# A change to a kernel

A Trainium2 kernel in raw Bass. Each change is traced through the code before it is run; then its result is given, and at the end why.

## The inputs

From the reference program:

~~~python
D_MODEL = 1024
BATCH = 1
SEQ = 256
DEPTH = 1
CHUNK = 64
Q_BLOCK = 128
SSM_WIDTH = D_MODEL // 2
SSM_GROUP = 16
SSM_GROUPS = SSM_WIDTH // SSM_GROUP
SSM_STATE = 64
ATT_HEADS = 4
ATT_SUB_DIM = 64
ATT_V_DIM = 2 * ATT_SUB_DIM
ATT_QK_WIDTH = ATT_HEADS * 2 * ATT_SUB_DIM
ATT_V_WIDTH = ATT_HEADS * ATT_V_DIM
IN_WIDTH = SSM_WIDTH + 2 * ATT_QK_WIDTH + ATT_V_WIDTH + 2 * D_MODEL
N_EXPERTS = 32
TOP_K = 4
D_EXPERT = D_MODEL
SWIGLU_ALPHA = 1.702
SWIGLU_LIMIT = 7.0
MOE_BLOCK = 256
RMS_EPS = 1e-6
kernel_name = "hybrid_s5_diffattn_moe_block"
~~~

The reference program's inputs, by name, type and shape:

~~~text
x: float32 [1, 256, 1024]
norm1_g: float32 [1, 1024]
w_in: float32 [1, 1024, 4096]
b_gate: float32 [1, 2048]
ssm_a_re: float32 [1, 32, 64]
ssm_a_im: float32 [1, 32, 64]
ssm_log_dt: float32 [1, 32]
ssm_b_re: float32 [1, 32, 64, 16]
ssm_b_im: float32 [1, 32, 64, 16]
ssm_c_re: float32 [1, 32, 16, 64]
ssm_c_im: float32 [1, 32, 16, 64]
ssm_d: float32 [1, 512]
ssm_w_glu: float32 [1, 512, 512]
ssm_b_glu: float32 [1, 512]
q_norm_g: float32 [1, 64]
k_norm_g: float32 [1, 64]
lambda_q1: float32 [1, 64]
lambda_k1: float32 [1, 64]
lambda_q2: float32 [1, 64]
lambda_k2: float32 [1, 64]
subln_g: float32 [1, 128]
w_proj_ssm: float32 [1, 512, 1024]
w_proj_att: float32 [1, 512, 1024]
w_out: float32 [1, 1024, 1024]
norm2_g: float32 [1, 1024]
w_router: float32 [1, 1024, 32]
b_router: float32 [1, 32]
w_up: float32 [1, 32, 1024, 2048]
b_up: float32 [1, 32, 2048]
w_down: float32 [1, 32, 1024, 1024]
b_down: float32 [1, 32, 1024]
~~~

## The kernel

This version passes the check below. Parts that the changes do not touch are left out, as marked.

~~~python
import math
from contextlib import ExitStack
import concourse.bass as bass
from concourse import mybir
ALU = mybir.AluOpType
ACT = mybir.ActivationFunctionType
F32 = mybir.dt.float32
I32 = mybir.dt.int32
U32 = mybir.dt.uint32
AX = mybir.AxisListType.X
P = 128
D = 1024
TOK = 256
TT = TOK // P
KT = D // P
G, PS, H = 32, 64, 16
GG = G // 2
S = G * H
# ... lines 19 to 23 left out
CHUNK = 64
E, TOPK = 32, 4
SLOTS = 64
EXTRA = TOK * TOPK // (SLOTS + 1)
TURN = E // 2
ALPHA, LIMIT, EPS = 1.702, 7.0, 1e-6
LAMBDA_INIT = 0.8 - 0.6 * math.exp(0.0)
BIG = 1e30
ROUND = 1.5 * 2.0 ** 23
TWO_PI_1 = 6.28125
TWO_PI_2 = 0.0019350051879882812
TWO_PI_3 = 2 * math.pi - TWO_PI_1 - TWO_PI_2
PIECE = 256
# ... lines 37 to 50 stand in the diff
        KB = 256
        arena = ctx.enter_context(nc.sbuf_tensor("arena", [P, 207 * KB], F32))
        u_dram = nc.dram_tensor("u_scratch", (TOK, S), F32, kind="Internal").ap()
        table_dram = nc.dram_tensor("table_scratch", (P, 3), I32, kind="Internal").ap()
# ... lines 55 to 65 left out
        UT, DT = KT // 2, KT // 4
# ... lines 67 to 72 left out
        dn_w = [[at(kb, 4, D) for kb in (64, 80)], [at(kb, 4, D) for kb in (176, 120)]]
# ... lines 74 to 88 left out
        wg = at(68, 4, 4, P)
        u_tm = at(92, TT, S)
        S_sb = at(92, 4, 2, P)
        hx = at(96, TT, D)
# ... lines 93 to 98 left out
        xT = at(84, KT, TOK)
        diag = at(194, TT, P)
# ... lines 101 to 108 left out
        yg = at(160, 4, TOK)
# ... lines 110 to 116 left out
        prob = at(188, 2, 2 * TOK)
# ... lines 118 to 127 left out
        yT = at(196, 4, TOK)
        ident = at(200, P)
        ones = at(200.5, P)
# ... lines 131 to 167 left out
        warm = sm(288, 1)
# ... lines 169 to 191 left out
        actT = at(142, 4, 2, SLOTS)
        actT_last = at(144, 4, 2, SLOTS)
        y_s = at(142, 4 * P)
        selw = at(146, TT, P)
        swT = at(147, TT, P)
        swT_last = at(148, TT, P)
# ... lines 198 to 207 left out
        rank = at(149, TT, E)
# ... lines 209 to 212 left out
        before = at(204.5, E)
# ... lines 214 to 221 left out
        B = [ctx.enter_context(nc.psum_tensor(f"bank{i}", [P, 512], F32)) for i in range(8)]
# ... lines 223 to 228 left out
        dn_in = [[ctx.enter_context(nc.semaphore(f"dn{i}_in_{parity}")) for i in range(DT)]
# ... lines 230 to 234 left out
        def halves(i):
# ... lines 236 to 275 left out
        def _(sp):
# ... lines 277 to 404 left out
            for odd in (1, 3):
# ... lines 406 to 418 left out
                if odd == 1:
# ... lines 420 to 422 left out
                    load_row(up_w[1][0][:, 0], 3, 1).then_inc(s["ahead_in"], 16)
# ... lines 424 to 433 left out
            fourth_last = sp.value_load(table_row[0:1, 2:3], min_val=E - 4, max_val=E + EXTRA - 3)
# ... lines 435 to 459 left out
            for r, arrived in enumerate((s["up_tail"], up_in[1][1])):
                sp.dma_start(up_w[1][1][:, r], w_up[bass.ds(last, 1), 2 * P:4 * P, :]
                             .rearrange("o (p r) (h n) -> r p (o h) n", r=2, h=2)[r]).then_inc(arrived, 16)
            sp.wait_ge(s["dn_used"], DT * last_b - 2 * DT + 1)
            load_dn(last_b, last, 1, 0)
            sp.wait_ge(s["dn_used"], DT * last_b - 2 * DT + 2)
            for half, arrived in enumerate((s["dn_tail"], dn_in[1][1])):
# ... lines 467 to 476 stand in the diff
            steps = [0]
            def link(ins):
# ... lines 479 to 490 stand in the diff
            link(pool.affine_select(out=ltri, in_=ltri, compare_op=ALU.is_gt, fill=0.0, base=0,
                                    pattern=[[1, P]], channel_multiplier=-1))
            for half in range(2):
                lo = 64 * half
                for row in range(2):
                    q0, k0 = P * row, P * row + CHUNK
                    pool.affine_select(out=tq[lo:lo + 64, q0:q0 + CHUNK], in_=tq[lo:lo + 64, q0:q0 + CHUNK],
                                       compare_op=ALU.not_equal, fill=1.0, base=-row,
                                       pattern=[[0, CHUNK]], channel_multiplier=1)
                    last = pool.affine_select(out=tk[lo:lo + 64, k0:k0 + CHUNK],
                                              in_=tk[lo:lo + 64, k0:k0 + CHUNK],
                                              compare_op=ALU.not_equal, fill=-BIG, base=-row,
                                              pattern=[[0, CHUNK]], channel_multiplier=1)
                link(last)
            pool.iota(iota, pattern=[[1, 5 * SLOTS]], base=1, channel_multiplier=0,
                      allow_small_or_imprecise_dtypes=True)
            link(pool.iota(iop, pattern=[[0, 1]], base=-E, channel_multiplier=1,
# ... lines 508 to 513 left out
            pool.wait_ge(s["xT"], 4)
            pool.wait_ge(s["x_rs"], 3)
            for t in range(TT):
                for half in range(2):
                    o = (slice(None), slice(4 * half, 4 * half + 4), slice(P * t, P * t + P))
                    pool.tensor_tensor(xnT[o], xT[o],
                                       x_scale[:, P * t:P * t + P].unsqueeze(1).to_broadcast([P, 4, P]), ALU.mult)\
                        .then_inc(s["xn"], 1)
            pool.wait_ge(s["xn"], 4)
            pool.wait_ge(s["u_sb"], 2)
            pool.dma_start(u_dram.rearrange("(t p) n -> p t n", p=P), u_tm).then_inc(s["dram_out"], 16)
            pool.wait_ge(s["dram_out"], 16)
            for j in range(4):
                pool.dma_start(uc[32 * j:32 * j + 32],
                               u_dram[:, P * j:P * j + P].rearrange("(c s) n -> c s n", s=L))\
                    .then_inc(s["u_back"], 16)
            pool.wait_ge(s["win_t"], 1)
            pool.memset(MM, 0.0).then_inc(s["m_zero"], 1)
            pool.wait_ge(s["m_zero"], 1)
            for t, lo in ((0, 64), (1, 0)):
                pool.tensor_copy(qz[lo:lo + 64, t], tq[lo:lo + 64].unsqueeze(1).to_broadcast([64, HEADS, TOK]))
                pool.tensor_copy(kz[lo:lo + 64, t], tk[lo:lo + 64].unsqueeze(1).to_broadcast([64, HEADS, TOK]))\
                    .then_inc(s["kz_fill"], 1)
                pool.wait_ge(s["kz_fill"], t + 1)
            pool.wait_ge(s["yg"], 3)
# ... lines 539 to 553 left out
            pool.dma_start(table_dram, table_i[:, 0:3]).then_inc(s["dram_out"], 16)
            pool.wait_ge(s["dram_out"], 32)
# ... lines 556 to 558 left out
        def _(pe):
# ... lines 560 to 564 left out
            def transposes(jobs):
                for dst, src in jobs:
                    last = pe.transpose(dst, src, ident[0:src.shape[0], 0:src.shape[0]])
                return last
# ... lines 569 to 577 stand in the diff
                pe.wait_ge(x_in[t], 16)
                for half in range(2):
                    transposes([(B[2 * t + half][:, P * k:P * k + P],
                                 hx[:, t, P * (4 * half + k):P * (4 * half + k) + P]) for k in range(4)])\
                        .then_inc(s["xT_ps"], 1)
            turn_x(0)
            def z_piece(i, tokens, bank, t):
                piece_arrived(i)
                for k in range(4):
                    last = pe.matmul(B[bank][:, :], tokens[:, 4 * (i % 2) + k, P * t:P * t + P],
                                     halves(i)[:, k, :], start=(i % 2 == 0 and k == 0),
# ... lines 589 to 592 left out
            pe.wait_ge(s["xT"], 1)
            pe.wait_ge(s["first_in"], 16)
            for k in range(4):
                if k == 2:
                    piece_arrived(0)
                pe.matmul(B[0][:, :], xT[:, k, 0:P], halves(0)[:, k, :], start=(k == 0), stop=False)
            pe.wait_ge(s["aT_in"], 1)
            transposes([(B[4][:, GG * i:GG * i + GG], natA[0:GG, i, :]) for i in range(4)])\
                .then_inc(s["aT_ps"], 1)
            turn_x(1)
            pe.wait_ge(s["xT"], 3)
            z_piece(0, xT, 1, 1)
            pe.wait_ge(s["diag"], 1)
            pe.matmul(B[7][:, 0:TOK], ones, diag.rearrange("p t n -> p (t n)"), start=True, stop=True)\
                .then_inc(s["scale_ps"], 1)
            pe.wait_ge(s["xT"], 4)
            z_piece(1, xT, 0, 0)
            pe.wait_ge(s["c_in"], 64)
            for ri in range(2):
                transposes([(B[5 + ri][:, P * i:P * i + P], c_sb[:, ri, i].rearrange("p d n -> p (d n)"))
                            for i in range(4)]).then_inc(s["cT_ps"], 1)
            z_piece(1, xT, 1, 1)
            pe.wait_ge(s["xn"], 4)
            for i in range(2, 8):
                if i == 4:
                    pe.wait_ge(s["cT"], 1)
                for t in range(TT):
                    z_piece(i, xnT, 2 * (i // 2) + t, t)
            def gate_tile(n):
                i = 8 + n // 2
                piece_arrived(i)
                if n < 2:
                    pe.wait_ge(s["u_sb"], n + 1)
                else:
                    pe.wait_ge(s["gate_sb"], n - 1)
# ... lines 628 to 630 left out
                last.then_inc(s["gate_ps"] if n % 2 == 0 else piece_used, 1)
            for n in (0, 1):
                gate_tile(n)
            pe.wait_ge(s["win_t"], 1)
# ... lines 635 to 683 left out
            def chunk_outputs():
                pe.wait_ge(s["m_in"], 16 * L * 4)
                pe.wait_ge(s["s_prev"], 2)
                for slot in range(4):
                    def o(q):
                        return B[6 + slot // 2][32 * q:32 * q + 32, 256 * (slot % 2):256 * (slot % 2) + 256]
                    for n, (prev, cc) in enumerate(((Spr, CR), (Spi, CI))):
                        for q in range(4):
                            i = 4 * slot + q
                            pe.matmul(o(q), prev[:, i, :], cc[:, i, :, H:H + P], start=(n == 0), stop=False,
                                      skip_group_check=True, tile_position=(0, 32 * q))
# ... lines 695 to 841 left out
            def counts():
                for u in range(TT):
                    last = pe.matmul(B[7][:, 0:E], ones, R1[:, E * u:E * u + E], start=(u == 0), stop=(u == 1),
                                     skip_group_check=True)
                last.then_inc(s["rk_ps"], 1)
            for t in range(TT):
                for i in range(21, PIECES):
# ... lines 849 to 852 left out
                    if t == 1 and c >= 2:
                        for half in range(2):
# ... lines 855 to 860 left out
                            if c == 3:
                                last.then_inc(s["out_ps"], 1)
# ... lines 863 to 872 left out
                    if c % 2 == 1:
                        last.then_inc(s["out_ps"], 1)
# ... lines 875 to 880 left out
            def gather_first(t, columns=range(2)):
                pe.wait_ge(s["sel"], t + 1)
                for j in columns:
# ... lines 884 to 887 left out
                    if t == TT - 1:
                        last.then_inc(s["first_rows"], 1)
            def turn_first(j):
                pe.wait_ge(s["row_right"] if j else s["row_left"], 1)
                transposes([(B[2 + j][:, P * r:P * r + P], xrow[:, P * (2 * j + r):P * (2 * j + r) + P])
                            for r in range(2)]).then_inc(s["xg_ps"], 1)
            def dense():
                pe.matmul(B[5][:, 0:256], ident, hx[:, 0, 0:256], start=True, stop=True, skip_group_check=True)
# ... lines 896 to 902 left out
            def gather(nth):
                pe.wait_ge(s["sel"], nth + 1)
                for t in range(TT):
                    for n in range(2):
                        last = pe.matmul(B[2][64 * n:64 * n + 64, :], selg[:, t, :],
                                         hx[:, t, 512 * n:512 * n + 512], start=(t == 0), stop=(t == TT - 1),
                                         skip_group_check=True)
                last.then_inc(s["xr_ps"], 1)
            def turn_rows(nth):
# ... lines 912 to 925 stand in the diff
                    .then_inc(s["swt_ps"], 1)
            def turn_weights():
                pe.wait_ge(s["gw"], 1)
                transposes([(B[4][0:2 * E, P * t:P * t + P], gw[:, t].rearrange("p n e -> p (n e)")) for t in range(TT)]).then_inc(s["gT_ps"], 1)
            def weighted_biases():
                pe.wait_ge(s["gT"], 1)
                pe.wait_ge(s["bd_in"], 32)
                for t in range(TT):
# ... lines 934 to 939 stand in the diff
                pe.wait_ge(s["xg"], 1 if first else b + 2)
                order = ORDER_0 if first else ORDER_LAST if last_block or next_to_last else ORDER
                for j in order:
                    if first and j == 1:
                        pe.wait_ge(s["xg"], 2)
                    if last_block and j == order[-1]:
                        pass
                    elif j < SHARED:
                        if not (ahead and j == 0):
                            pe.wait_ge(up_in[parity][j], 16 * b + 16)
                    else:
                        if ahead and j == SHARED:
                            pe.wait_ge(s["ahead_in"], 16 * (6 if b == 1 else 11))
                        pe.wait_ge(up_in[parity][j], 8 * b + (8 if parity else 16))
                    by_row = [(r, n) for r in range(2) for n in range(2)]
                    by_bank = [(r, n) for n in range(2) for r in range(2)]
                    rows = [[up_w[parity][j][:, r, q // 2, 512 * (q % 2):512 * (q % 2) + 512] for q in range(4)]
# ... lines 957 to 959 left out
                    if last_block and j == order[-1]:
                        by_bank = by_row
                        pe.wait_ge(s["up_tail"], 16)
                    for r, n in (by_bank if j == order[-1] else by_row):
                        if last_block and j == order[-1] and (r, n) == (1, 0):
                            pe.wait_ge(up_in[parity][j], 16 * b + 16)
                        for h in range(2):
                            last = pe.matmul(B[n][64 * h:64 * h + 64, :], xg[:, 2 * j + r, :],
                                             rows[r][2 * h + n],
                                             start=False, stop=(j == order[-1] and r == 1),
                                             skip_group_check=True)
                        if first and j == 0 and (r, n) == by_row[1]:
                            last.then_inc(s["row_used"], 1)
                        if j == order[-1] and (r, n) == (1, 0):
                            last.then_inc(s["up_half"], 1)
                    last.then_inc(s["up_used"], 1)
                    if last_block and j == order[1]:
                        pe.wait_ge(s["ysb"], b)
                        turn_selection(b)
                if last_block:
                    scatter(tokens=(0,))
                elif not first:
                    pe.wait_ge(s["ysb"], b)
                    if opening:
# ... lines 984 to 989 stand in the diff
                    gather(b + 2)
                pe.wait_ge(s["act"], b + 1)
                pe.wait_ge(s["swT"], b + 1)
                transposes([(B[3][:, P * j:P * j + P], act_s[:, P * j:P * j + P]) for j in range(4)])\
                    .then_inc(s["aT2_ps"], 1)
                if last_block:
                    scatter(tokens=(1,))
                if not last_block:
                    pe.wait_ge(s["glu_sb"], 2 * b + 2)
                    if not first:
# ... lines 1000 to 1009 stand in the diff
                                         dn_w[parity][k // 4][:, k % 4, 512 * n:512 * n + 512],
# ... lines 1011 to 1016 stand in the diff
            gather_first(1)
            counts()
            turn_first(0)
# ... lines 1020 to 1022 left out
            fourth_last = pe.value_load(table_row[0:1, 2:3], min_val=E - 4, max_val=E + EXTRA - 3)
            last_b = fourth_last + 3
            expert_block(1, 1, ahead=True, opening=True)
            expert_block(2, 0)
            expert_block(3, 1, ahead=True)
            expert_block(4, 0, biased=True)
            with pe.Fori(5, last_b - 2, 2) as b:
                expert_block(b, 1)
                expert_block(b + 1, 0)
# ... lines 1032 to 1039 stand in the diff
                .then_inc(s["dt_in"], 16)
            act.dma_start(g1_rows[0:KT, :], a["norm1_g"][0].rearrange("(k p) -> k p", p=P)).then_inc(s["g1_in"], 16)
# ... lines 1042 to 1048 stand in the diff
            for t in range(TT):
                act.wait_ge(x_in[t], 16)
                act.activation(x_junk[:, t, :], hx[:, t, :], ACT.Square, accum_out=xs[:, t:t + 1])\
# ... lines 1052 to 1058 stand in the diff
            act.activation(x_scale, B[7][:, 0:TOK], ACT.Copy).then_inc(s["x_rs"], 1)
            act.activation(tr[:, 3, :], tr[:, 2, :], ACT.Sin)
            act.activation(tr[:, 4, :], tr[:, 1, :], ACT.Sin).then_inc(s["sincos"], 1)
# ... lines 1062 to 1068 stand in the diff
                act.wait_ge(s["cp_zero"], 1)
                for t in range(2):
                    o = slice(64 * t, 64 * t + 64)
                    act.activation(padded[o, :, t, :], dense[o].rearrange("p g e h -> p g (e h)"), ACT.Copy)
            def norm_squares(n, dst):
                act.wait_ge(piece_used, 4 + 2 * n)
                for t in range(TT):
                    act.activation(dst[:, t, :], B[2 + 2 * n + t][:, :], ACT.Square)\
                        .then_inc(s["q_sq"], 1)
# ... lines 1078 to 1081 left out
            act.wait_ge(s["qk_var"], 1)
            act.activation(qv, qv, ACT.Sqrt).then_inc(s["qk_rs"], 1)
            act.wait_ge(piece_used, 8)
            for t in range(TT):
                act.activation(v_tm[:, t, :], B[6 + t][:, :], ACT.Copy).then_inc(s["v_sb"], 1)
            act.wait_ge(s["vec_in"], 16 * 10)
            def gate(n):
                if n % 2 == 0:
                    act.wait_ge(s["gate_ps"], n // 2 + 1)
                else:
                    act.wait_ge(piece_used, 9 + n // 2)
                act.activation(gates[:, n, :], B[n % 2][:, 0:TOK],
                               ACT.Sigmoid, bias=bgate[:, n:n + 1]).then_inc(s["gate_sb"], 1)
            for n in range(2):
                gate(n)
            for f in range(8):
                act.wait_ge(s["wT_ps"], f + 1)
                act.activation(WIN_M[:, 2 * f:2 * f + 2].rearrange("p a b c -> p (a b c)"),
                               B[4 + f % 4][:, :], ACT.Copy).then_inc(s["wT_sb"], 1)
            act.wait_ge(s["u_back"], 64)
            act.activation(uc2.rearrange("p r s h -> p s r h"), uc.rearrange("p s (r h) -> p s r h", h=H),
                           ACT.Copy).then_inc(s["u_turn"], 1)
            for f in range(2):
                act.wait_ge(s["kk_ps"], f + 1)
                act.activation(KK[:, 2 * f:2 * f + 2].rearrange("p a b c -> p (a b c)"),
                               B[4 + f][:, :], ACT.Copy).then_inc(s["kk_sb"], 1)
            for m in range(2):
                act.wait_ge(s["U_ps"], m + 1)
                act.activation(U[:, 4 * m:4 * m + 4].rearrange("p a b c -> p (a b c)"),
                               B[6 + m][:, :], ACT.Copy).then_inc(s["U_sb"], 1)
            gate(2)
            for m in range(2):
                act.wait_ge(s["st_ps"], m + 1)
                act.activation(S_sb[:, 2 * m:2 * m + 2].rearrange("p a b c -> p (a b c)"),
                               B[6 + m][:, :], ACT.Copy).then_inc(s["st_sb"], 1)
            gate(3)
            def chunk_outputs():
                for m in range(2):
                    act.wait_ge(s["y_ps"], m + 1)
                    for i in range(2):
                        act.activation(Y_sb[:, :, 2 * m + i].rearrange("p t g h -> p g t h"),
                                       B[6 + m][:, 256 * i:256 * i + 256]
                                       .rearrange("p (g t h) -> p g t h", g=2, h=H),
                                       ACT.Copy).then_inc(s["y_sb"], 1)
# ... lines 1126 to 1140 left out
            def turned(u):
# ... lines 1142 to 1194 left out
            def h_square(t, half):
                act.wait_ge(s["h"], 2 * t + half + 1)
                if t + half > 0:
                    act.wait_ge(s["x_sq"], 2 + 2 * t + half)
                act.activation(h_junk, hx[:, t, 512 * half:512 * half + 512],
                               ACT.Square, accum_out=xs2[:, t, half:half + 1]).then_inc(s["x_sq"], 1)
            def h_turned(t, half):
# ... lines 1202 to 1204 left out
                act.activation(hT[:, 4 * half:4 * half + 4, :],
                               B[4 + half][:, :].rearrange("p (k n) -> p k n", k=4),
                               ACT.Copy).then_inc(s["hT"], 1)
# ... lines 1208 to 1217 left out
            for quarter, total in enumerate((xs2[:, 1, 1:2], xs_right)):
                act.wait_ge(s["h"], 4 + quarter)
                act.wait_ge(s["x_sq"], 5 + quarter)
                act.activation(h_junk[:, 0:256], hx[:, 1, 512 + 256 * quarter:768 + 256 * quarter],
                               ACT.Square, accum_out=total).then_inc(s["x_sq"], 1)
                act.wait_ge(s["hT_ps"], 4 + quarter)
                act.activation(hT[:, 4 + 2 * quarter:6 + 2 * quarter, :],
                               B[1 if quarter else 5][:, 0:256].rearrange("p (k n) -> p k n", k=2),
                               ACT.Copy).then_inc(s["hT"], 1)
            h_scale(1)
            act.wait_ge(s["first_rows"], 1)
            act.activation(xrow.rearrange("q (j r p) -> q j r p", j=2, r=2)[:, 0],
                           B[2][:, 0:256].rearrange("q (p r) -> q r p", r=2), ACT.Copy).then_inc(s["row_left"], 1)
# ... lines 1231 to 1234 left out
            def gathered_rows(nth):
                act.wait_ge(s["xr_ps"], nth - 1)
                act.activation(xrow.rearrange("q (j r p) -> q j r p", j=2, r=2),
                               B[2][:, :].rearrange("q (j p r) -> q j r p", j=2, r=2), ACT.Copy).then_inc(s["xrow"], 1)
            def selection_turned(b, home):
                act.wait_ge(s["swt_ps"], b + 1)
                act.activation(home.rearrange("p a b -> p (a b)"), B[3][:, 0:2 * P], ACT.Copy).then_inc(s["swT"], 1)
            def expert_block(b, last_block=False):
                if last_block:
                    selection_turned(b, swT_last)
                for n in range(2):
                    act.wait_ge(s["glu_sb"], 2 * b + n + 1)
                    act.activation(part(sig_t, n), part(glu_t, n), ACT.Sigmoid, scale=ALPHA).then_inc(s["sig"], 1)
                if not last_block:
                    selection_turned(b, swT)
                    gathered_rows(b + 2)
# ... lines 1251 to 1258 stand in the diff
            fourth_last = act.value_load(table_row[0:1, 2:3], min_val=E - 4, max_val=E + EXTRA - 3)
            last_b = fourth_last + 3
# ... lines 1261 to 1266 stand in the diff
            def link(ins):
                steps[0] += 1
                ins.then_inc(s["dve_step"], 1)
                dve.wait_ge(s["dve_step"], steps[0])
            TTo, TS, STT = dve.tensor_tensor, dve.tensor_scalar, dve.scalar_tensor_tensor
            def turned(t, half):
                dve.wait_ge(s["xT_ps"], 2 * t + half + 2)
                TTo(xT[:, 4 * half:4 * half + 4, P * t:P * t + P],
                    B[2 * t + half][:, :].rearrange("p (k n) -> p k n", k=4),
                    g1[:, 4 * half:4 * half + 4].unsqueeze(2).to_broadcast([P, 4, P]), ALU.mult)\
                    .then_inc(s["xT"], 1)
            def x_variance(t):
                x_rms = xs[:, t:t + 1]
                dve.wait_ge(s["x_sq"], t + 1)
                link(TS(x_rms, x_rms, 1.0 / D, EPS, ALU.mult, ALU.add))
                dve.reciprocal(x_rms, x_rms).then_inc(s["x_var"], 1)
            dve.wait_ge(s["xT_ps"], 1)
            link(dve.tensor_copy(g1, B[7][:, 0:KT]))
            for half in range(2):
                turned(0, half)
            dve.wait_ge(s["dt"], 1)
            dve.wait_ge(s["a_in"], 32)
# ... lines 1289 to 1292 left out
            last.then_inc(s["aT_in"], 1)
            x_variance(0)
            for half in range(2):
                turned(1, half)
            x_variance(1)
            dve.wait_ge(s["x_rs"], 2)
            for t in range(TT):
                last = TS(diag[:, t, :], ident, xr[:, t:t + 1], None, ALU.mult)
            last.then_inc(s["diag"], 1)
            dve.wait_ge(s["aT_ps"], 1)
            link(dve.tensor_copy(pa.rearrange("p a b -> p (a b)"), B[4][:, 0:4 * GG]))
            kk, r, rc = tr[:, 0, :], tr[:, 1, :], tr[:, 2, :]
            sn, cs = tr[:, 4, :], tr[:, 3, :]
            link(TS(kk, pa[:, 3, :], 1 / (2 * math.pi), ROUND, ALU.mult, ALU.add))
            link(TS(kk, kk, ROUND, None, ALU.subtract))
            link(STT(r, kk, -TWO_PI_1, pa[:, 3, :], ALU.mult, ALU.add))
            link(STT(r, kk, -TWO_PI_2, r, ALU.mult, ALU.add))
            link(STT(r, kk, -TWO_PI_3, r, ALU.mult, ALU.add))
# ... lines 1311 to 1317 stand in the diff
                    n *= d
                t = []
                for v in room:
# ... lines 1321 to 1330 left out
            dve.wait_ge(s["sincos"], 1)
# ... lines 1332 to 1346 left out
            link(TS(t2, Pr[:, :, 1], 1.0, None, ALU.subtract))
# ... lines 1348 to 1357 left out
            dve.wait_ge(s["b_in"], 32)
            cmul(bbr, bbi, br_raw, bi_raw, per_pair(cfr, H), per_pair(cfi, H), (GG, H))
            for ri, dst in enumerate((cTr, cTi)):
                dve.wait_ge(s["cT_ps"], ri + 1)
# ... lines 1362 to 1364 left out
            last.then_inc(s["cT"], 1)
            dve.wait_ge(s["cT"], 1)
            dve.wait_ge(s["lam_in"], 64)
            for i in range(2):
# ... lines 1369 to 1375 stand in the diff
            TTo(tA, four(Pr, 9, 0), four(cTr, 9, 1), ALU.mult)
            link(TTo(tB, four(Pi, 9, 0), four(cTi, 9, 1), ALU.mult))
            TTo(c_re, tA, tB, ALU.subtract).then_inc(s["cp_ready"], 1)
            dve.wait_ge(s["cp_ready"], 1)
            TTo(tA, four(Pr, 9, 0), four(cTi, 9, 1), ALU.mult)
            link(TTo(tB, four(Pi, 9, 0), four(cTr, 9, 1), ALU.mult))
            STT(c_im, tA, -1.0, tB, ALU.mult, ALU.subtract).then_inc(s["cp_ready"], 1)
            dve.wait_ge(s["cp_ready"], 2)
# ... lines 1384 to 1390 left out
            TTo(WIv, tAw, tBw, ALU.add).then_inc(s["win_t"], 1)
            dve.wait_ge(s["q_sq"], 4)
# ... lines 1393 to 1396 left out
            link(TS(qv, qv, 1.0 / SUB, EPS, ALU.mult, ALU.add))
            dve.reciprocal(qv, qv).then_inc(s["qk_var"], 1)
            dve.wait_ge(s["qk_rs"], 1)
            for n, dst in enumerate((q_tm, k_tm)):
                for t in range(TT):
                    TTo(dst[:, t, :].rearrange("p (g d) -> p g d", d=SUB),
                        B[2 + 2 * n + t][:, :].rearrange("p (g d) -> p g d", d=SUB),
                        qv[:, n, t, :].unsqueeze(2).to_broadcast([P, 8, SUB]), ALU.mult)\
                        .then_inc(s["qk_tm"], 1)
            dve.wait_ge(s["lam_n"], 1)
            link(TTo(lamv[:, 4:5], lamv[:, 1:2], lamv[:, 0:1], ALU.subtract))
            link(TS(lamv[:, 4:5], lamv[:, 4:5], LAMBDA_INIT, None, ALU.subtract))
# ... lines 1409 to 1418 left out
            for n in (1, 2, 4, 8, 15):
                cmul(Rr[:, :, n + 1:2 * n + 1], Ri[:, :, n + 1:2 * n + 1], Rr[:, :, 1:n + 1], Ri[:, :, 1:n + 1],
                     per_pair(Rr[:, :, n], n), per_pair(Ri[:, :, n], n), (GG, n), scratch_2)
# ... lines 1422 to 1428 stand in the diff
            dve.wait_ge(s["d_in"], 64)
            link(TTo(dd.rearrange("p i t h -> p (i t) h"), dB.rearrange("p i t h -> p (i t) h"),
                     hsel.unsqueeze(1).to_broadcast([P, 8, H]), ALU.mult))
# ... lines 1432 to 1434 left out
            dve.wait_ge(s["kz_fill"], 2)
            dve.wait_ge(s["vec_in"], 16 * 10)
            for n, (dst, gain) in enumerate(((qz, qg), (kz, kg))):
                for t in range(TT):
                    dve.wait_ge(s["qkT_ps"], 2 * n + t + 1)
                    for sub in range(2):
                        o = slice(64 * sub, 64 * sub + 64)
                        last = TS(dst[o, sub, :, P * t:P * t + P],
                                  B[2 + t][o, :].rearrange("p (h q) -> p h q", h=HEADS),
                                  gain[o], None, ALU.mult)
                    last.then_inc(s["qkT"], 1)
# ... lines 1446 to 1453 left out
            def rows_of(e):
                TS(bsel, ones[:, 0:SLOTS], e_rows[:, bass.ds(e, 1)], None, ALU.mult).then_inc(s["bsel"], 1)
            def row_max(u):
                t = u % 2
                dve.wait_ge(s["score"], u + 1)
                if u >= 2:
                    dve.wait_ge(s["prob"], 2 * (u - 1))
                link(dve.tensor_reduce(smx[:, u % 2, :], B[2 + u % 2][:, :].rearrange("p (s k) -> p s k", s=2)
                                       [:, :, 0:P * (t + 1)], AX, ALU.max))
                TS(nmx[:, u % 2, :], smx[:, u % 2, :], -SUB ** -0.5, None, ALU.mult).then_inc(s["smax"], 1)
            def difference(u):
                t = u % 2
                dve.wait_ge(s["prob"], 2 * u + 2)
                link(dve.reciprocal(rinv[:, u % 2, :], rsum[:, u % 2, :]))
                link(TTo(rinv[:, u % 2, 1:2], rinv[:, u % 2, 1:2], lamv[:, 4:5], ALU.mult))
                if u >= 2:
                    dve.wait_ge(s["w_ps"], u - 1)
                wu = wmix[:, u % 2, 0:P * (t + 1)]
                link(TS(wu, probs(u, 1), rinv[:, u % 2, 1:2], None, ALU.mult))
                STT(wu, probs(u, 0), rinv[:, u % 2, 0:1], wu, ALU.mult, ALU.add).then_inc(s["wt"], 1)
# ... lines 1474 to 1575 left out
                dve.tensor_reduce(R1[:, E * t:E * t + E], one_k[:, t], AX, ALU.add).then_inc(s["routed"], 1)
# ... lines 1577 to 1641 left out
            dve.tensor_copy(xrow.rearrange("q (j r p) -> q j r p", j=2, r=2)[:, 1],
                            B[3][:, 0:256].rearrange("q (p r) -> q r p", r=2)).then_inc(s["row_right"], 1)
# ... lines 1644 to 1677 left out
            link(TS(tabf[:, 0:1], tabf[:, 0:1], float(E - 1), None, ALU.min))
            link(TTo(tabf[:, 1:2], iop, tabf[:, 1:2], ALU.subtract))
            link(TS(tabf[:, 1:2], tabf[:, 1:2], 1.0, float(SLOTS), ALU.add, ALU.mult))
            link(TS(tabf[:, 3:4], tabf[:, 3:4], -1.0, 1.0, ALU.mult, ALU.add))
            link(TTo(tabf[:, 1:2], tabf[:, 1:2], tabf[:, 3:4], ALU.mult))
            link(TS(tabf[:, 1:2], tabf[:, 1:2], 0.0, 3.0 * SLOTS, ALU.max, ALU.min))
            link(TTo(tabf[:, 1:2], tabf[:, 1:2], tabf[:, 5:6], ALU.max))
            link(TS(tabf[:, 2:3], cum[:, E - 1:E], 0.5, 0.5 * E + 0.25, ALU.mult, ALU.add))
            link(TS(tabf[:, 2:3], tabf[:, 2:3], ROUND, None, ALU.add))
            link(TS(tabf[:, 2:3], tabf[:, 2:3], ROUND, 2.0, ALU.subtract, ALU.mult))
            link(TS(tabf[:, 2:3], tabf[:, 2:3], 4.0, None, ALU.subtract))
# ... lines 1689 to 1694 left out
            fourth_last = dve.value_load(table_row[0:1, 2:3], min_val=E - 4, max_val=E + EXTRA - 3)
            last_b = fourth_last + 3
            def entry(b):
                return [dve.value_load(table_row[0:1, bass.ds(3 * b + n, 1)], min_val=0, max_val=m)
                        for n, m in ((0, E - 1), (1, 4 * SLOTS))]
# ... lines 1700 to 1710 stand in the diff
        "w_router", "b_router", "w_up", "b_up", "w_down", "b_down"]
def kernel(**inputs):
    import numpy as np
    import concourse.bacc as bacc
# ... lines 1715 to 1725 left out
~~~

## The check

Each version is built for the chip and then run in the instruction-level simulator with its race detector on. The run must end, and the outputs must be finite and agree with the reference within bounds. A version can fail by a data race, a semaphore race, a deadlock, NaN or inf, wrong values, a read of memory that it has not written, or a refusal by the build. The simulator fills memory that was never written with NaN and refuses most reads of bytes that still belong to an earlier tile. The race detector takes semaphore waits and drains, with what follows from them, as order. Queue order serves between TensorE's matmuls and transposes, except in the row-tile case below; on another engine it does not order a compute instruction's write after an earlier compute instruction's read, whatever the distance. It also counts as data races, when nothing orders them, two engines on one PSUM bank and 32-partition quadrant, reads included; two matmuls from different row tiles of one tiling mode into one bank and quadrant; and two Pool instructions in which different Q7 cores both read or both write the same 16 partitions, the cores being counted from each operand's start partition. A wait on an engine's compute instruction covers its earlier compute instructions. Most reads of SBUF or PSUM bytes last written under another tensor's name are refused, padding included.

## Change 1, to the kernel above

~~~diff
--- before.py
+++ after.py
@@ -37,14 +37,14 @@
 PIECES = 25
 LC = 3 * E
 RING = 3
-SEMS = """diag scale_ps ident a_in c_in b_in vec_in d_in lam_in dve_step pool_step x_sq x_var x_rs xn xT_ps xT dt aT_in
- aT_ps cT_ps trig sincos win_t cp_ready u_sb dram_out u_back q_sq v_sb qk_var qk_rs qk_tm wT_ps wT_sb
+SEMS = """diag scale_ps consts a_in c_in b_in vec_in d_in lam_in dve_step pool_step x_sq x_var x_rs xn xT_ps xT dt aT_in
+ aT_ps cT_ps act_in sincos win_t cp_ready u_sb dram_out u_back q_sq v_sb qk_var qk_rs qk_tm wT_ps wT_sb
  kk_ps kk_sb kk_d m_zero m_in cp_zero U_ps U_sb st_ps st_sb sT_ps s_prev y_ps y_sb yT_ps gelu_sq
- gelu_w gelu_s yT glu_ps glu_s yg gate_sb qkT_ps qkT kz_fill score smax prob lam_e lam_n wt w_ps
+ gelu_w gelu_s yT glu_ps glu_s yg gate_sb qkT_ps qkT kz_fill score smax prob lam_n wt w_ps
  w_sb oT_ps o_sq o_ms o_var o_rs oT ps_ssm ps_att mixed h h_var h_rs wr_g hT_ps hT lg_ps top_e
  top_x gw rk_ps gT_ps gT bd_in bsel table_in table sel xr_ps xrow xg_ps xg swt_ps swT glu_sb
  sig act aT2_ps aT2 ysb summed up_used dn_used bup_used dsel fin fin_out wr_in loop_z u_turn
- ahead_in up_tail dn_tail wg gated first_rows row_left row_right cT g1_in gate_ps out_ps rank routed o_read row_used up_half warm first_in dt_in""".split()
+ ahead_in up_tail dn_tail wg gated first_rows row_left row_right cT g1_in gate_ps out_ps rank routed o_read row_used up_half dn_half fin_right first_in dt_in""".split()
 def mixer_and_experts(nc, a, out):
     ctx = ExitStack()
     with ctx:
@@ -467,10 +467,8 @@
                 sp.dma_start(dn_w[1][1][:, 2 * half:2 * half + 2], w_dn[bass.ds(last, 1), 4 * P:8 * P, :]
                              .rearrange("o (p q r) n -> q p (o r) n", q=2, r=2)[half]).then_inc(arrived, 16)
             for t in range(TT):
-                for n in range(2):
-                    sp.wait_ge(s["fin"], 2 * t + n + 1)
-                    sp.dma_start(out[0, P * t:P * t + P, 512 * n:512 * n + 512],
-                                 hx[:, t, 512 * n:512 * n + 512]).then_inc(s["fin_out"], 16)
+                sp.wait_ge(s["fin"], 3 + t)
+                sp.dma_start(out[0, P * t:P * t + P, 0:512], hx[:, t, 0:512]).then_inc(s["fin_out"], 16)
             sp.wait_ge(s["fin_out"], 64)
         @block.gpsimd
         def _(pool):
@@ -479,12 +477,12 @@
                 steps[0] += 1
                 ins.then_inc(s["pool_step"], 1)
                 pool.wait_ge(s["pool_step"], steps[0])
-            pool.memset(warm, 0.0).then_inc(s["warm"], 1)
-            pool.wait_ge(s["warm"], 1)
-            pool.memset(ones, 1.0).then_inc(s["warm"], 1)
+            pool.memset(warm, 0.0).then_inc(s["consts"], 1)
+            pool.wait_ge(s["consts"], 1)
+            pool.memset(ones, 1.0).then_inc(s["consts"], 1)
             link(pool.memset(ident, 0.0))
             pool.affine_select(out=ident, in_=ident, compare_op=ALU.not_equal, fill=1.0, base=0,
-                               pattern=[[-1, P]], channel_multiplier=1).then_inc(s["ident"], 1)
+                               pattern=[[-1, P]], channel_multiplier=1).then_inc(s["consts"], 1)
             pool.memset(ltri, 1.0)
             pool.memset(tq, 0.0)
             link(pool.memset(tk, 0.0))
@@ -569,9 +567,9 @@
             def idle_products(n):
                 for _ in range(n):
                     pe.matmul(B[6][:, 0:P], ones, ones, start=True, stop=True, skip_group_check=True)
-            pe.wait_ge(s["warm"], 2)
+            pe.wait_ge(s["consts"], 2)
             idle_products(8)
-            pe.wait_ge(s["ident"], 1)
+            pe.wait_ge(s["consts"], 3)
             pe.wait_ge(s["g1_in"], 16)
             pe.transpose(B[7][:, 0:KT], g1_rows[0:KT, :], ident[0:KT, 0:KT]).then_inc(s["xT_ps"], 1)
             def turn_x(t):
@@ -912,14 +910,20 @@
                 pe.wait_ge(s["xrow"], nth - 1)
                 transposes([(B[2][:, P * j:P * j + P], xrow[:, P * j:P * j + P]) for j in range(4)])\
                     .then_inc(s["xg_ps"], 1)
-            def scatter(tokens=range(TT), turned=swT, last=False, opening=False):
+            def scatter(tokens=range(TT), turned=swT, opening=False):
                 for t in tokens:
                     for n in range(2):
                         r = slice(64 * n, 64 * n + 64)
-                        product = pe.matmul(B[4 + 2 * t + n][:, :], turned[r, t, :], y_s[r, :], start=opening,
-                                            stop=last, skip_group_check=True)
-                        if last:
-                            product.then_inc(s["summed"], 1)
+                        pe.matmul(B[4 + 2 * t + n][:, :], turned[r, t, :], y_s[r, :], start=opening,
+                                  stop=False, skip_group_check=True)
+            def scatter_last(c):
+                cols = slice(256 * c, 256 * c + 256)
+                for t in range(TT):
+                    for n in range(2):
+                        r = slice(64 * n, 64 * n + 64)
+                        product = pe.matmul(B[4 + 2 * t + n][:, cols], swT_last[r, t, :], y_s[r, cols], start=False,
+                                            stop=True, skip_group_check=True)
+                    product.then_inc(s["summed"], 1)
             def turn_selection(b):
                 pe.wait_ge(s["dsel"], b + 1)
                 transposes([(B[3][:, P * t:P * t + P], selw[:, t, :]) for t in range(TT)])\
@@ -934,6 +938,11 @@
                     for n in range(2):
                         rows = slice(E * n, E * n + E)
                         pe.matmul(B[4 + 2 * t + n][:, :], gwT[rows, P * t:P * t + P], bdn[rows, :],
+                                  start=False, stop=False, skip_group_check=True)
+            def residual():
+                for t in range(TT):
+                    for n in range(2):
+                        pe.matmul(B[4 + 2 * t + n][:, :], ident, hx[:, t, 512 * n:512 * n + 512],
                                   start=False, stop=False, skip_group_check=True)
             def expert_block(b, parity, first=False, ahead=False, next_to_last=False, last_block=False,
                              opening=False, biased=False):
@@ -984,6 +993,7 @@
                         pe.wait_ge(s["gT"], 1)
                     if biased:
                         weighted_biases()
+                        residual()
                     scatter(opening=opening)
                 if not last_block:
                     turn_selection(b)
@@ -1000,10 +1010,8 @@
                         up_bias(b + 1)
                     turn_rows(b + 2)
                 pe.wait_ge(s["aT2"], b + 1)
-                for k in range(KT):
-                    if last_block and k == KT - 4:
-                        pe.wait_ge(s["dn_tail"], 16)
-                    elif k % 4 == 0 or (last_block and k == KT - 2):
+                for k in range(KT // 2 if last_block else KT):
+                    if k % 4 == 0:
                         pe.wait_ge(dn_in[parity][k // 4], 8 * b + (8 if parity else 16))
                     for n in range(2):
                         last = pe.matmul(B[3][64 * n:64 * n + 64, :], (actT_last if last_block else actT)[:, k % 4, k // 4, :],
@@ -1011,6 +1019,17 @@
                                          start=(k == 0), stop=(k == KT - 1), skip_group_check=True)
                     if k % 4 == 3:
                         last.then_inc(s["dn_used"], 1)
+                for c in range(2 if last_block else 0):
+                    for k in range(KT // 2, KT):
+                        if c == 0 and k == KT - 4:
+                            pe.wait_ge(s["dn_tail"], 16)
+                        elif c == 0 and k == KT - 2:
+                            pe.wait_ge(dn_in[parity][1], 8 * b + (8 if parity else 16))
+                        for n in range(2):
+                            last = pe.matmul(B[3][64 * n:64 * n + 64, 256 * c:256 * c + 256], actT_last[:, k % 4, 1, :],
+                                             dn_w[parity][1][:, k % 4, 512 * n + 256 * c:512 * n + 256 * c + 256],
+                                             start=False, stop=(k == KT - 1), skip_group_check=True)
+                    last.then_inc(s["dn_used"] if c else s["dn_half"], 1)
                 if first:
                     up_bias(1)
                     turn_weights()
@@ -1032,8 +1051,9 @@
             expert_block(last_b - 2, 1)
             expert_block(last_b - 1, 0, next_to_last=True)
             expert_block(last_b, 1, last_block=True)
-            pe.wait_ge(s["ysb"], fourth_last + 4)
-            scatter(turned=swT_last, last=True)
+            for c in range(2):
+                pe.wait_ge(s["ysb"], fourth_last + 4 + c)
+                scatter_last(c)
         @block.scalar
         def _(act):
             act.dma_start(dts[0:GG], a["ssm_log_dt"][0].rearrange("(g t) -> g t", t=2))\
@@ -1042,7 +1062,7 @@
             for src, o in ((a["ssm_a_re"], 0), (a["ssm_a_im"], 1)):
                 act.dma_start(natA[0:GG, o, :], src[0].rearrange("(g t) p -> g (t p)", t=2))\
                     .then_inc(s["a_in"], 16)
-            act.wait_ge(s["warm"], 1)
+            act.wait_ge(s["consts"], 1)
             act.activation(warm, warm, ACT.Exp)
             act.wait_ge(s["dt_in"], 16)
             act.activation(dts[0:GG], dts[0:GG], ACT.Exp).then_inc(s["dt"], 1)
@@ -1052,7 +1072,7 @@
                     .then_inc(s["x_sq"], 1)
                 act.wait_ge(s["x_var"], t + 1)
                 act.activation(xr[:, t:t + 1], xs[:, t:t + 1], ACT.Sqrt).then_inc(s["x_rs"], 1)
-            act.wait_ge(s["trig"], 1)
+            act.wait_ge(s["act_in"], 1)
             act.activation(mg[:, 0, :], pa[:, 2, :], ACT.Exp)
             act.activation(mg[:, 1, :], pa[:, 2, :], ACT.Exp, scale=float(L))
             act.wait_ge(s["scale_ps"], 1)
@@ -1062,7 +1082,7 @@
             for t in range(TT):
                 act.wait_ge(piece_used, 2)
                 act.activation(u_tm[:, t, :], B[t][:, :], ACT.Copy, scale=xr[:, t:t + 1]).then_inc(s["u_sb"], 1)
-            act.wait_ge(s["lam_e"], 1)
+            act.wait_ge(s["act_in"], 2)
             act.activation(lamv[:, 0:2], lamv[:, 2:4], ACT.Exp).then_inc(s["lam_n"], 1)
             def spread(n, dense, padded):
                 act.wait_ge(s["cp_ready"], n + 1)
@@ -1251,8 +1271,16 @@
                 act.wait_ge(s["aT2_ps"], b + 1)
                 act.activation((actT_last if last_block else actT).rearrange("p a b c -> p (a b c)"), B[3][:, :], ACT.Copy)\
                     .then_inc(s["aT2"], 1)
-                act.wait_ge(s["dn_used"], DT * b + DT)
-                act.activation(y_s, B[3][:, :], ACT.Copy).then_inc(s["ysb"], 1)
+                for c in range(2 if last_block else 0):
+                    if c == 0:
+                        act.wait_ge(s["dn_half"], 1)
+                    else:
+                        act.wait_ge(s["dn_used"], DT * b + DT)
+                    act.activation(y_s[:, 256 * c:256 * c + 256], B[3][:, 256 * c:256 * c + 256], ACT.Copy)\
+                        .then_inc(s["ysb"], 1)
+                if not last_block:
+                    act.wait_ge(s["dn_used"], DT * b + DT)
+                    act.activation(y_s, B[3][:, :], ACT.Copy).then_inc(s["ysb"], 1)
             act.wait_ge(s["loop_z"], 1)
             expert_block(0)
             act.wait_ge(s["table_in"], 16)
@@ -1261,6 +1289,14 @@
             with act.Fori(1, last_b) as b:
                 expert_block(b)
             expert_block(last_b, last_block=True)
+            for c in range(2):
+                for t in range(TT):
+                    act.wait_ge(s["summed"], 2 * c + t + 1)
+                    act.activation(hx[:, t, 512 + 256 * c:768 + 256 * c], B[5 + 2 * t][:, 256 * c:256 * c + 256],
+                                   ACT.Copy).then_inc(s["fin_right"], 1)
+            for t in range(TT):
+                act.wait_ge(s["fin_right"], 3 + t)
+                act.dma_start(out[0, P * t:P * t + P, 512:], hx[:, t, 512:]).then_inc(s["fin_out"], 16)
         @block.vector
         def _(dve):
             steps = [0]
@@ -1311,7 +1347,7 @@
             link(TS(r, r, 3.1415925, -3.1415925, ALU.min, ALU.max))
             link(TS(rc, r, -1.0, None, ALU.mult))
             link(TTo(rc, rc, r, ALU.max))
-            TS(rc, rc, -1.0, math.pi / 2, ALU.mult, ALU.add).then_inc(s["trig"], 1)
+            TS(rc, rc, -1.0, math.pi / 2, ALU.mult, ALU.add).then_inc(s["act_in"], 1)
             def cmul(outr, outi, ar, ai, br, bi, shape, room=scratch):
                 n = 1
                 for d in shape:
@@ -1369,7 +1405,7 @@
                 last = dve.tensor_tensor_reduce(lamrow[:, 2 * i, :], lamrow[:, 2 * i, :],
                                                 lamrow[:, 2 * i + 1, :], 1.0, 0.0, ALU.mult, ALU.add,
                                                 lamv[:, 2 + i:3 + i])
-            last.then_inc(s["lam_e"], 1)
+            last.then_inc(s["act_in"], 1)
             def four(v, n, e):
                 return v.unsqueeze(2).to_broadcast([P, GG, n, H]) if e else \
                     v.unsqueeze(3).to_broadcast([P, GG, n, H])
@@ -1422,7 +1458,7 @@
             cmul(Rr[:, :, 31:32], Ri[:, :, 31:32], Rr[:, :, 30:31], Ri[:, :, 30:31],
                  Rr[:, :, 1:2], Ri[:, :, 1:2], (GG, 1), scratch_2)
             dve.tensor_copy(magz, per_pair(mg[:, 1, :], NC))
-            dve.wait_ge(s["ident"], 1)
+            dve.wait_ge(s["consts"], 3)
             link(dve.tensor_reduce(hsel, ident.rearrange("p (k h) -> p h k", h=H), AX, ALU.add))
             dve.tensor_reduce(e_rows, ident.rearrange("p (k e) -> p e k", e=E), AX, ALU.add)
             link(dve.memset(magz[:, :, 0], 0.0))
@@ -1700,11 +1736,11 @@
             with dve.Fori(1, last_b) as b:
                 expert_block(b, entry(b), entry(b + 1))
             expert_block(last_b, entry(last_b), None)
-            for t in range(TT):
-                for n in range(2):
-                    dve.wait_ge(s["summed"], 2 * t + n + 1)
-                    TTo(hx[:, t, 512 * n:512 * n + 512], hx[:, t, 512 * n:512 * n + 512],
-                        B[4 + 2 * t + n][:, :], ALU.add).then_inc(s["fin"], 1)
+            for c in range(2):
+                for t in range(TT):
+                    dve.wait_ge(s["summed"], 2 * c + t + 1)
+                    dve.tensor_copy(hx[:, t, 256 * c:256 * c + 256], B[4 + 2 * t][:, 256 * c:256 * c + 256])\
+                        .then_inc(s["fin"], 1)
 _INS = ["x", "norm1_g", "w_in", "b_gate", "ssm_a_re", "ssm_a_im", "ssm_log_dt", "ssm_b_re", "ssm_b_im",
         "ssm_c_re", "ssm_c_im", "ssm_d", "ssm_w_glu", "ssm_b_glu", "q_norm_g", "k_norm_g", "lambda_q1",
         "lambda_k1", "lambda_q2", "lambda_k2", "subln_g", "w_proj_ssm", "w_proj_att", "w_out", "norm2_g",
~~~

### Trace

**Step 1. Hunks in order.**
1. `SEMS`: drops `ident`, `trig`, `lam_e`, `warm`; adds `consts`, `act_in`, `dn_half`, `fin_right`.
2. Sync: two stores of `hx[:, t, 0:512]`, each behind `fin >= 3 + t`.
3. Pool: `warm`, `ones`, `ident` all increment `consts`.
4. PE start: waits `consts` 2 and 3.
5. PE: `scatter` loses `last`; new `scatter_last(c)` writes 256-column halves of B[4..7].
6. PE: new `residual()`, `ident` times `hx` into B[4..7], called in the `biased` block.
7. PE: the last block's down-projection into B[3] is split; k = 4..7 run per column half c; new `dn_half`.
8. PE tail: waits `ysb >= fourth_last + 4 + c`, then `scatter_last(c)`.
9. ACT: waits renamed to `consts` and `act_in`.
10. ACT: the last block copies B[3] to `y_s` in two halves.
11. ACT tail: copies B[5], B[7] into `hx[:, t, 512:]`, then stores; `fin_right`, `fin_out`.
12. DVE: `act_in` increments, `consts` 3 wait, tail copies B[4], B[6] into `hx[:, t, 0:512]`.

**Step 2. Names and `consts`.** Four names go and four come, so the semaphore count is unchanged. No printed line keeps a dropped name. Can a `consts` wait be met by the wrong increment? All three increments come from Pool. Value 1 is the `warm` memset, followed by `pool.wait_ge(s["consts"], 1)`, so it precedes the `ones` memset (2). `link(pool.memset(ident, 0.0))` then waits on a later Pool instruction, which covers the `ones` memset, before the `affine_select` (3) issues. The values are 1 = `warm`, 2 = `ones`, 3 = `ident`, matching ACT's 1, PE's 2 and 3, and DVE's 3.

**Step 3. `act_in`.** DVE increments it at `TS(rc, ...)` and at the last `tensor_tensor_reduce`. Between them stand `link(TS(t2, Pr[:, :, 1], ...))` and `dve.wait_ge(s["cT"], 1)`, waits on later DVE instructions, so the first increment is complete before the second issues. ACT waits for 1, then 2, in that order. `sincos`, which DVE waits on in between, needs only value 1, so there is no cycle.

**Step 4. `residual()`.** Operands: `ident` [128, 128] and a [128, 512] fp32 slice of `hx`, both SBUF, output one bank. `dense()` uses the same operand kinds. It runs in block 4, after block 1's `scatter(opening=True)` wrote B[4..7] whole with `start=True`, so the written-bits are set and `start=False` adds. The PE `gather` already reads `hx` in earlier blocks. Which values `hx` holds then is decided in left-out lines; the old tail added into the same `hx`, and no printed line writes it during the expert loop. The neighbours `weighted_biases` (32-row tiles) and `scatter` (64-row tiles) are of another tiling mode than this 128-row matmul, and the check counts only row tiles of one mode. No fault shown.

**Step 5. Counts in the last block.** Let b = `last_b` = `fourth_last + 3`, DT = 2. The first loop runs k = 0..3: wait on `dn_in[1][0]` at k = 0, `start=True` at k = 0 on both partition halves of B[3], `dn_used` incremented at k = 3. The second loop increments `dn_half` after c = 0 and `dn_used` after c = 1. The block adds 2 to `dn_used`, giving 2b + 2 = `DT * b + DT`, ACT's wait for c = 1. The waits on `dn_tail` (k = 4) and `dn_in[1][1]` (k = 6) are kept under c = 0, and c = 1 follows them on the same queue. The slice `512 * n + 256 * c` matches output columns `256 * c`. The sums are right.

**Step 6. B[3] in the last block.** PE order:
- c = 0: k = 4..7, n = 0, 1, writing `B[3][0:64, 0:256]` and `B[3][64:128, 0:256]`; the last matmul does `then_inc(s["dn_half"], 1)`.
- c = 1: the two waits are guarded by `c == 0`, so PE goes straight on with eight matmuls into `B[3][0:64, 256:512]` and `B[3][64:128, 256:512]`.

ACT order: `act.wait_ge(s["dn_half"], 1)`, then `act.activation(y_s[:, 0:256], B[3][:, 0:256], ACT.Copy)`, reading all 128 partitions, quadrants 0 to 3.

Does anything order that read against the c = 1 matmuls? ACT's latest wait covers PE only up to the last c = 0 matmul. PE has no wait between c = 0 and c = 1; its next wait on ACT, `ysb >= fourth_last + 4`, comes after `expert_block` returns, so after all c = 1 matmuls. The read and the writes are unordered in both directions. The columns differ, but the Trainium skill, "PSUM — Partial Sum Buffer", states that two engines on one bank and quadrant collide even at disjoint columns, and that guarding must be by bank and quadrant, not by address. The check counts the same pair as a data race. Every line of this path is printed, and the last block always runs. This is a PSUM bank conflict on B[3].

**Step 7. `ysb` and `scatter_last`.** Blocks 0..b−1 give `ysb` = b = `fourth_last + 3`; the two halves give +4 and +5, matching PE's waits for c = 0 and 1. `y_s[r, 0:256]` is read after +4, while ACT's second copy writes `y_s[:, 256:512]`, disjoint SBUF bytes. Row tiles n = 0 and 1 go to different banks, 4 + 2t and 5 + 2t. `summed` is incremented once per (c, t), values 1..4.

**Step 8. B[4..7] at the tail.** DVE waits `summed >= 1` and reads `B[4][:, 0:256]`; ACT waits the same and reads `B[5][:, 0:256]`. PE's `scatter_last(1)` writes `B[4][:, 256:512]` after only `ysb >= fourth_last + 5`. That increment comes from ACT before its tail copies, and says nothing of DVE. So the c = 0 reads of B[4..7] are unordered with the c = 1 matmuls into the same banks and quadrants: a second bank conflict, later than step 6. DVE and ACT themselves keep to different banks.

**Step 9. Stores.** `fin` values: (c0, t0) 1, (c0, t1) 2, (c1, t0) 3, (c1, t1) 4. Token tile t is complete at 3 + t, as sync waits; `fin_right` follows the same numbering for ACT's DMAs. `fin_out` gets two increments of 16 from sync and two from ACT, total 64, and is waited only at 64. The overwrite of `hx` follows `summed`, which covers PE's earlier reads. No deadlock arises.

**Step 10. Weighing.** The merged semaphores close by the waits in steps 2 and 3, the counts agree, and no printed operand is illegal for the build. The first fault met is the ACT copy of `B[3][:, 0:256]` behind `dn_half`, unordered with the c = 1 matmuls into B[3]; the missing order holds on every schedule. The conflict on B[4..7] stands behind it and is of the same class. The forecast is a data race, a PSUM bank conflict.

Verdict before the run: it fails with a data race (chance of passing: 4 in 100).

### Result

The version failed with a data race.

~~~text
PsumBankConflict: PSUM bank conflict (core 0): Activation READ(bank3) and the earlier PE WRITE(bank3) both use PSUM bank 3, partitions 0-31, and nothing orders them: the earlier instruction is PE instruction #2890 and engine Activation is only synchronized with PE instructions through #2883.
Prior Instruction I-2600 :  PE Matmult out=[dt.float32@bank3_set+256:[[512, 64], [1, 256]]] in=[dt.float32@arena_set+34048:[[52992, 128], [1, 256]], dt.float32@arena_set+37312:[[52992, 128], [1, 64]]] start_tensor_calc=False stop_tensor_calc=True tile_size=(128, 64) tile_position=(0, 0) 
Current Instruction I-2918 : ACT Activation wait:S[dn_half]>=1 out=[dt.float32@arena_set+36352:[[52992, 128], [1, 256]]] in=[dt.float32@bank3_set:[[512, 128], [1, 256]], 0, 1, 0] func=ActivationFunctionType.Copy  update:S[ysb]++1
~~~

## Trying a fix

Step 6 found this fault: ACT's copy behind `dn_half` reads B[3], partitions 0-31, unordered with the c = 1 write at column 256, PE #2890, beyond #2883. Splitting by partition half, not column, separates quadrants; in `scatter_last` it also separates banks, curing step 8's conflict without extra waits.

~~~diff
--- before.py
+++ after.py
@@ -468,5 +468,5 @@
                              .rearrange("o (p q r) n -> q p (o r) n", q=2, r=2)[half]).then_inc(arrived, 16)
             for t in range(TT):
-                sp.wait_ge(s["fin"], 3 + t)
+                sp.wait_ge(s["fin"], 1 + t)
                 sp.dma_start(out[0, P * t:P * t + P, 0:512], hx[:, t, 0:512]).then_inc(s["fin_out"], 16)
             sp.wait_ge(s["fin_out"], 64)
@@ -918,11 +918,8 @@
                                   stop=False, skip_group_check=True)
             def scatter_last(c):
-                cols = slice(256 * c, 256 * c + 256)
+                r = slice(64 * c, 64 * c + 64)
                 for t in range(TT):
-                    for n in range(2):
-                        r = slice(64 * n, 64 * n + 64)
-                        product = pe.matmul(B[4 + 2 * t + n][:, cols], swT_last[r, t, :], y_s[r, cols], start=False,
-                                            stop=True, skip_group_check=True)
-                    product.then_inc(s["summed"], 1)
+                    pe.matmul(B[4 + 2 * t + c][:, :], swT_last[r, t, :], y_s[r, :], start=False,
+                              stop=True, skip_group_check=True).then_inc(s["summed"], 1)
             def turn_selection(b):
                 pe.wait_ge(s["dsel"], b + 1)
@@ -1026,8 +1023,7 @@
                         elif c == 0 and k == KT - 2:
                             pe.wait_ge(dn_in[parity][1], 8 * b + (8 if parity else 16))
-                        for n in range(2):
-                            last = pe.matmul(B[3][64 * n:64 * n + 64, 256 * c:256 * c + 256], actT_last[:, k % 4, 1, :],
-                                             dn_w[parity][1][:, k % 4, 512 * n + 256 * c:512 * n + 256 * c + 256],
-                                             start=False, stop=(k == KT - 1), skip_group_check=True)
+                        last = pe.matmul(B[3][64 * c:64 * c + 64, :], actT_last[:, k % 4, 1, :],
+                                         dn_w[parity][1][:, k % 4, 512 * c:512 * c + 512],
+                                         start=False, stop=(k == KT - 1), skip_group_check=True)
                     last.then_inc(s["dn_used"] if c else s["dn_half"], 1)
                 if first:
@@ -1277,5 +1273,5 @@
                     else:
                         act.wait_ge(s["dn_used"], DT * b + DT)
-                    act.activation(y_s[:, 256 * c:256 * c + 256], B[3][:, 256 * c:256 * c + 256], ACT.Copy)\
+                    act.activation(y_s[64 * c:64 * c + 64, :], B[3][64 * c:64 * c + 64, :], ACT.Copy)\
                         .then_inc(s["ysb"], 1)
                 if not last_block:
@@ -1290,11 +1286,9 @@
                 expert_block(b)
             expert_block(last_b, last_block=True)
-            for c in range(2):
-                for t in range(TT):
-                    act.wait_ge(s["summed"], 2 * c + t + 1)
-                    act.activation(hx[:, t, 512 + 256 * c:768 + 256 * c], B[5 + 2 * t][:, 256 * c:256 * c + 256],
-                                   ACT.Copy).then_inc(s["fin_right"], 1)
             for t in range(TT):
-                act.wait_ge(s["fin_right"], 3 + t)
+                act.wait_ge(s["summed"], 3 + t)
+                act.activation(hx[:, t, 512:], B[5 + 2 * t][:, :], ACT.Copy).then_inc(s["fin_right"], 1)
+            for t in range(TT):
+                act.wait_ge(s["fin_right"], 1 + t)
                 act.dma_start(out[0, P * t:P * t + P, 512:], hx[:, t, 512:]).then_inc(s["fin_out"], 16)
         @block.vector
@@ -1737,9 +1731,7 @@
                 expert_block(b, entry(b), entry(b + 1))
             expert_block(last_b, entry(last_b), None)
-            for c in range(2):
-                for t in range(TT):
-                    dve.wait_ge(s["summed"], 2 * c + t + 1)
-                    dve.tensor_copy(hx[:, t, 256 * c:256 * c + 256], B[4 + 2 * t][:, 256 * c:256 * c + 256])\
-                        .then_inc(s["fin"], 1)
+            for t in range(TT):
+                dve.wait_ge(s["summed"], t + 1)
+                dve.tensor_copy(hx[:, t, 0:512], B[4 + 2 * t][:, :]).then_inc(s["fin"], 1)
 _INS = ["x", "norm1_g", "w_in", "b_gate", "ssm_a_re", "ssm_a_im", "ssm_log_dt", "ssm_b_re", "ssm_b_im",
         "ssm_c_re", "ssm_c_im", "ssm_d", "ssm_w_glu", "ssm_b_glu", "q_norm_g", "k_norm_g", "lambda_q1",
~~~

ACT reads partitions 0-63 of B[3] while PE writes 64-127. At the tail DVE reads B[4] and B[6] after `summed` 1 and 2, ACT reads B[5] and B[7] after 3 and 4, and no bank is written after its wait. `fin` and `fin_right` reach 2, `fin_out` still 64. `y_s` halves stay disjoint. The residual product, whose surroundings are partly left out, is the main remaining risk; passing is likely. Chance of passing: 87 in 100.

The patched version passed the check.

The pass confirms that partition halves of B[3] and whole banks in `scatter_last` leave neither conflict; it cures both without a new wait, though the hunks were not run apart and nothing was run on a chip. Given up are the column split and, in the tail, ACT's share of the c = 0 copies: DVE alone copies after c = 0, and ACT's begin with `summed` at 3. The `residual()` risk did not materialise.

## Why change 1 failed

The rule is that of the check and of the Trainium skill, "PSUM — Partial Sum Buffer": two engines on one bank and quadrant must be ordered, even at disjoint columns, while different quadrants of one bank may be used together. Before the change the copy waited for `dn_used >= DT * b + DT`, behind the last matmul into `B[3]`, and each tail read waited for the last matmul into its bank.

By that page a chip raises `PSUM_COLLISION` (status 1004) and colliding reads mostly return wrong data when the accesses overlap, which is likely here; not run on a chip.

The trace in hindsight. The forecast was right, and step 6 decided it. Step 4 rested on left-out lines for what `hx` holds in block 4; the patched version keeps `residual()` and passes, which settles it for the simulator. The conflict on B[4..7] in step 8 follows from the printed waits, but no run reported it, since the check stopped at bank 3; the patched version does not have it.

To carry over. When a PSUM result is split into column halves so that one half is copied out early, check whether the later half's matmuls write the same bank and quadrant with no wait on that copy. Disjoint columns of one bank do not separate two engines; separate banks, separate quadrants or a semaphore do.
